# A change to a kernel

A Trainium2 kernel in Tile. Each change is traced through the code before it is run; then its result is given, and at the end why.

## The inputs

From the reference program:

~~~python
D_MODEL = 1024
BATCH = 1
SEQ = 1024
DEPTH = 1
EXPAND = 2
D_MIX = EXPAND * D_MODEL
RET_WIDTH = D_MIX // 2
MLA_WIDTH = D_MIX - RET_WIDTH
RET_V_DIM = 128
RET_QK_DIM = 64
RET_HEADS = RET_WIDTH // RET_V_DIM
MLA_V = 128
MLA_NOPE = 64
MLA_ROPE = 32
MLA_HEADS = MLA_WIDTH // MLA_V
Q_LORA = 384
KV_LORA = 256
CHUNK = 128
Q_BLOCK = 128
ROPE_BASE = 10000.0
EPS = 1e-6
SPLIT_SIZES = (
    RET_HEADS * RET_QK_DIM,
    RET_HEADS * RET_QK_DIM,
    RET_WIDTH,
    RET_WIDTH,
    Q_LORA,
    KV_LORA,
    MLA_ROPE,
    MLA_WIDTH,
)
D_IN = sum(SPLIT_SIZES)
kernel_name = "hybrid_retention_mla_block"
_drawn_inputs = setup_inputs
def setup_inputs(seed: int = 0) -> dict:
    key = jax.random.key(seed)
    ks = jax.random.split(key, 24)
    f32 = jnp.float32
    def nrm(k, shape, scale):
        return jax.random.normal(k, shape, f32) * scale
    def gain(k, shape):
        return 1.0 + 0.02 * jax.random.normal(k, shape, f32)
    x = jax.random.normal(ks[0], (BATCH, SEQ, D_MODEL), f32)
    c = jax.random.normal(ks[1], (BATCH, D_MODEL), f32)
    offsets = jax.random.randint(ks[2], (BATCH, 1), 0, 4096, dtype=jnp.int32)
    positions = jnp.arange(SEQ, dtype=jnp.int32)[None, :] + offsets
    heads = np.arange(RET_HEADS, dtype=np.float32)
    base_logit = jnp.asarray(np.log(2.0 ** (5.0 + heads) - 1.0), f32)
    return {
        "x": x,
        "c": c,
        "positions": positions,
        "norm_w": gain(ks[3], (D_MODEL,)),
        "w_ada": nrm(ks[4], (D_MODEL, 3 * D_MODEL), 0.2 * D_MODEL ** -0.5),
        "b_ada": nrm(ks[5], (3 * D_MODEL,), 0.02),
        "w_in": nrm(ks[6], (D_MODEL, D_IN), D_MODEL ** -0.5),
        "ret_decay_logit_fwd": base_logit + 0.1 * jax.random.normal(ks[7], (RET_HEADS,), f32),
        "ret_decay_logit_bwd": base_logit + 0.1 * jax.random.normal(ks[8], (RET_HEADS,), f32),
        "ret_gn_w": gain(ks[9], (RET_HEADS, RET_V_DIM)),
        "q_norm_w": gain(ks[10], (Q_LORA,)),
        "w_uq": nrm(ks[11], (Q_LORA, MLA_HEADS * (MLA_NOPE + MLA_ROPE)), Q_LORA ** -0.5),
        "kv_norm_w": gain(ks[12], (KV_LORA,)),
        "w_ukv": nrm(ks[13], (KV_LORA, MLA_HEADS * (MLA_NOPE + MLA_V)), KV_LORA ** -0.5),
        "qn_nope_w": gain(ks[14], (MLA_NOPE,)),
        "qn_rope_w": gain(ks[15], (MLA_ROPE,)),
        "kn_nope_w": gain(ks[16], (MLA_NOPE,)),
        "kn_rope_w": gain(ks[17], (MLA_ROPE,)),
        "mla_out_norm_w": gain(ks[18], (MLA_WIDTH,)),
        "w_out": nrm(ks[19], (D_MIX, D_MODEL), D_MIX ** -0.5),
    }
def setup_inputs(seed=0):
    import zlib
    import numpy as np
    out = dict(_drawn_inputs(seed))
    spreads = {}
    factors = {'norm_w': 8.0,
     'b_ada': 3.923,
     'ret_gn_w': 8.0,
     'q_norm_w': 8.0,
     'kv_norm_w': 8.0,
     'qn_nope_w': 8.0,
     'qn_rope_w': 8.0,
     'kn_nope_w': 8.0,
     'kn_rope_w': 8.0,
     'mla_out_norm_w': 8.0}
    for name, (base, spread) in spreads.items():
        noise = np.random.default_rng([zlib.crc32(name.encode()), seed]).standard_normal(out[name].shape)
        drawn = base * np.exp(spread * noise) if base else spread * noise
        out[name] = __import__('jax').numpy.asarray(drawn.astype(out[name].dtype))
    for name, factor in factors.items():
        out[name] = (out[name] * factor).astype(out[name].dtype)
    return out
~~~

## The kernel

This version passes the check below. Parts that the changes do not touch are left out, as marked.

~~~python
from contextlib import ExitStack
import numpy as np
import concourse.bass as bass
import concourse.tile as tile
from concourse import mybir
from concourse.masks import make_identity
F32 = mybir.dt.float32
F32R = mybir.dt.float32r
I32 = mybir.dt.int32
AF = mybir.ActivationFunctionType
ALU = mybir.AluOpType
AX = mybir.AxisListType
PSUM = bass.MemoryType.PSUM
DRAM = bass.MemoryType.DRAM
P = 128
D = 1024
S = 1024
KT = D // P
NT = S // P
H = 8
QL = 384
KL = 256
EPS = 1e-6
MAGIC = 12582912.0
def body(tc, I, O):
    nc = tc.nc
    V, A, G, T, SY = nc.vector, nc.scalar, nc.gpsimd, nc.tensor, nc.sync
    top = ExitStack()
    const = top.enter_context(tc.tile_pool(name="const", bufs=1))
    dram = top.enter_context(tc.tile_pool(name="dram", bufs=1, space=DRAM))
    def ctile(name, cols, dt=F32):
        return const.tile([P, cols], dt, name=name, tag=name)
    sm_in = ctile("small", SMALL_N)
    SY.dma_start(out=sm_in, in_=I["small"])
    pos_i = ctile("pos", NT, I32)
    A.dma_start(out=pos_i, in_=I["pos"])
    (c_sb, nw, bada, lgt, gnw, qnw, kvnw, qk96, rw, monw, rowc, invf, rel) = (
        sm_in[:, o:o + n] for o, n in SMALL.values())
    rel = rel.rearrange("p (a b) -> p a b", a=3)
    ident = ctile("ident", P)
    make_identity(nc, ident)
    ones = ctile("ones", 1)
    V.memset(ones, 1.0)
    neghalf = ctile("neghalf", 24)
    V.memset(neghalf, -0.5)
    epst = ctile("epst", 24)
    V.memset(epst, EPS)
    def rstd(out, ms, n):
        e = const.tile([P, 24], F32, name="rs_e", tag="rs_e", bufs=3)
        G.tensor_tensor(out=e[:, :n], in0=ms, in1=epst[:, :n], op=ALU.add)
        G.tensor_tensor(out=out, in0=e[:, :n], in1=neghalf[:, :n], op=ALU.pow)
    def mm3(out, lh, ll, rh, rl, first, last, **kw):
        T.matmul(out, lh, rh, start=first, stop=False, **kw)
        T.matmul(out, lh, rl, start=False, stop=False, **kw)
        T.matmul(out, ll, rh, start=False, stop=last, **kw)
    p_lat = None
    s_h = ExitStack()
    s_ring = ExitStack()
    p_h = s_h.enter_context(tc.tile_pool(name="ph", bufs=1, side="left", reuse_waits="tile"))
    p_ring = s_ring.enter_context(tc.tile_pool(name="ring", bufs=7, side="right", reuse_waits="tile"))
    def split(raw, shape, tag_h="wh", tag_l="wl", pool=None, eng=G):
        pool = pool or p_ring
        n = raw.shape[1]
        hi = pool.tile([P, n], F32R, name=tag_h, tag=tag_h)
        lo = pool.tile([P, n], F32R, name=tag_l, tag=tag_l)
        A.copy(out=hi, in_=raw)
        eng.tensor_tensor(out=lo, in0=raw, in1=hi, op=ALU.subtract)
        return hi.rearrange(*shape[0], **shape[1]), lo.rearrange(*shape[0], **shape[1])
    def wpage(src, n, k, pool=None, tag="wr", bufs=2):
        raw = (pool or p_ring).tile([P, n], F32, name="wr", tag=tag, bufs=bufs)
        SY.dma_start(out=raw, in_=src)
        return split(raw, (("p (k n) -> p k n",), {"k": k}))
    ps1 = ExitStack()
    pp = ps1.enter_context(tc.tile_pool(name="ps1", bufs=1, space=PSUM, reuse_waits="tile"))
    def acc(n=512):
        return pp.tile([P, n], F32, name="acc", tag="acc", bufs=NACC)
    def sm(n=512):
        return pp.tile([P, n], F32, name="sm", tag="sm", bufs=8 - NACC)
    hh = [p_h.tile([P, S], F32R, name=f"hh{k}", tag=f"hh{k}") for k in range(KT)]
    hl = [p_h.tile([P, S], F32R, name=f"hl{k}", tag=f"hl{k}") for k in range(KT)]
    modg = ctile("modg", KT)
    s_w = [None] * KT
    ts_ = lambda t: slice(t * P, (t + 1) * P)
    rts = ExitStack()
    p_rc = rts.enter_context(tc.tile_pool(name="rc", bufs=1, side="left", reuse_waits="tile"))
    st = ExitStack()
    p_st = st.enter_context(tc.tile_pool(name="start", bufs=1, side="left", reuse_waits="tile"))
    sc_col = ctile("sc_col", KT)
    A.activation(sc_col, c_sb, AF.Silu)
    sc = p_ring.tile([P, D], F32, name="sc", tag="wh")
    def bcast_row(dst, r):
        for half in range(2):
            ps = sm()
            for q in range(4):
                t = half * 4 + q
                T.matmul(ps[:, ts_(q)], r[:, t:t + 1].broadcast_to([P, P]), ident, start=True, stop=True)
            A.copy(out=dst[:, half * 512:(half + 1) * 512], in_=ps)
    bcast_row(sc, sc_col)
    xn = p_st.tile([P, KT, S], F32, name="xn", tag="xn")
    r_x = ctile("r_x", NT)
    msq = ctile("msq", NT)
    def wa_tile(f, pool, tag, bufs):
        wa = pool.tile([P, D], F32, name="wa", tag=tag, bufs=bufs)
        SY.dma_start(out=wa, in_=I["w_ada"][f])
        return wa
    ld = {}
    def load(*what):
        for kind, n in what:
            src = {"s": I["w_ada"][KT + n], "b": I["w_ada"][n], "x": I["x"][ts_(n)], "w": I["w_ret"][0][n % 4]}[kind]
            if kind == "w":
                t_ = p_ring.tile([P, D], F32, name="wr", tag="wr", bufs=2)
            elif kind == "x" and n in WLX:
                t_ = p_ring.tile([P, D], F32, name="xl", tag="wl")
            else:
                t_ = p_st.tile([P, D], F32, name="x", tag="xw", bufs=XW)
            SY.dma_start(out=t_, in_=src)
            ld[kind, n] = t_
    def x_tile(t, bank):
# ... lines 119 to 125 left out
        V.tensor_scalar(out=msq[:, t:t + 1], in0=msq[:, t:t + 1], scalar1=1.0 / D, scalar2=EPS, op0=ALU.mult, op1=ALU.add)
        G.tensor_tensor(out=r_x[:, t:t + 1], in0=msq[:, t:t + 1], in1=neghalf[:, 0:1], op=ALU.pow)
        V.tensor_scalar(out=x_, in0=x_, scalar1=r_x[:, t:t + 1], scalar2=None, op0=ALU.mult)
        for z in range(2):
            ps = bank()
            for q in range(4):
                T.transpose(ps[:, ts_(q)], x_[:, ts_(4 * z + q)], ident)
            dst, src = xn[:, 4 * z:4 * z + 4, ts_(t)], ps.rearrange("p (a b) -> p a b", a=4)
            if z == 0:
# ... lines 135 to 139 left out
    V.scalar_tensor_tensor(out=c1, in0=bada[:, KT:2 * KT], scalar=1.0, in1=nw, op0=ALU.add, op1=ALU.mult)
    def modulation(k):
        mp = p_st.tile([P, 2], F32, name="mp", tag="mp", bufs=3)
        for i, kind in enumerate("sb"):
            wa = ld[kind, k]
            V.scalar_tensor_tensor(out=wa, in0=wa, scalar=1.0, in1=sc, op0=ALU.mult, op1=ALU.mult,
                                   accum_out=mp[:, i:i + 1])
        b1 = p_st.tile([P, 2], F32, name="b1", tag="b1", bufs=3)
        V.scalar_tensor_tensor(out=b1[:, 0:1], in0=mp[:, 0:1], scalar=nw[:, k:k + 1], in1=c1[:, k:k + 1],
                               op0=ALU.mult, op1=ALU.add)
        V.tensor_tensor(out=b1[:, 1:2], in0=mp[:, 1:2], in1=bada[:, k:k + 1], op=ALU.add)
        b1s[k] = b1
    def features(k, half):
        sl = slice(half * 512, half * 512 + 512)
        A.activation(xn[:, k, sl], xn[:, k, sl], AF.Identity, bias=b1s[k][:, 1:2], scale=b1s[k][:, 0:1])
        i0 = A.copy(out=hh[k][:, sl], in_=xn[:, k, sl])
        V.tensor_tensor(out=hl[k][:, sl], in0=xn[:, k, sl], in1=hh[k][:, sl], op=ALU.subtract)
        return i0
    w0, acc0 = [], []
    def w_page(j):
        w0.append(split(ld["w", j], (("p (k n) -> p k n",), {"k": 2}), eng=V))
    def products(k, lo, hi):
        wh, wl = w0[k // 2]
        for t in range(lo, hi):
            mm3(acc0[t], hh[k][:, ts_(t)], hl[k][:, ts_(t)], wh[:, k % 2], wl[:, k % 2], k == 0, k == KT - 1)
    rtmp = p_ring.tile([P, 4, NT, 32], F32, name="rtmp", tag="wh")
    load(*(("x", t) for t in range(4)), ("s", 0), ("b", 0), ("w", 0), *(("x", t) for t in range(4, 8)))
# ... lines 167 to 174 left out
    for t in range(4, 8):
        x_tile(t, sm)
    acc0 += [sm() for _ in range(4)]
    for k in range(KT):
        if k:
            modulation(k)
        if k % 2 == 0 and k + 2 < KT:
            load(("w", k // 2 + 1))
        if 3 <= k + 2 < KT:
            load(("s", k + 2), ("b", k + 2))
        if k and k % 2 == 0:
            w_page(k // 2)
        for half in range(2):
# ... lines 188 to 194 left out
    V.scalar_tensor_tensor(out=lt[0], in0=lgt, scalar=-1.0, in1=lgt, op0=ALU.mult, op1=ALU.max)
    A.activation(lt[1], lt[0], AF.Exp, scale=-1.0)
    V.tensor_scalar(out=lt[2], in0=lt[1], scalar1=2.0, scalar2=None, op0=ALU.add)
    V.reciprocal(out=lt[2], in_=lt[2])
    V.tensor_tensor(out=lt[1], in0=lt[1], in1=lt[2], op=ALU.mult)
    V.tensor_tensor(out=lt[2], in0=lt[1], in1=lt[1], op=ALU.mult)
    V.memset(lt[3], 1.0 / 17.0)
    for m in (15, 13, 11, 9, 7, 5, 3, 1):
        V.tensor_tensor(out=lt[3], in0=lt[3], in1=lt[2], op=ALU.mult)
        V.tensor_scalar(out=lt[3], in0=lt[3], scalar1=1.0 / m, scalar2=None, op0=ALU.add)
    V.tensor_tensor(out=lt[3], in0=lt[3], in1=lt[1], op=ALU.mult)
    V.tensor_scalar(out=lt[4], in0=lgt, scalar1=0.0, scalar2=None, op0=ALU.min)
    V.scalar_tensor_tensor(out=lg, in0=lt[3], scalar=-2.0, in1=lt[4], op0=ALU.mult, op1=ALU.add)
    lgs = ctile("lgs", H)
    V.tensor_copy(out=lgs[0:64], in_=lg[0:64, 0:8])
    V.tensor_copy(out=lgs[64:128], in_=lg[64:128, 8:16])
    gch = ctile("gch", H)
    A.activation(gch, lgs, AF.Exp, scale=128.0)
    kfac = const.tile([P, H, 2], F32, name="kfac", tag="kfac")
    A.activation(kfac[:, :, 0], lg[:, 0:8], AF.Exp, scale=rowc[:, 0:1])
    A.activation(kfac[:, :, 1], lg[:, 8:16], AF.Exp, scale=rowc[:, 1:2])
    V.tensor_scalar(out=kfac, in0=kfac, scalar1=0.125, scalar2=None, op0=ALU.mult)
    qfac = p_rc.tile([P, H, P], F32, name="qfac", tag="qfac")
    mask = p_rc.tile([P, H, P], F32, name="mask", tag="mask")
    after = ExitStack()
    after.enter_context(tc.issue_after(x_last.ins))
    for h in range(H):
        A.activation(qfac[:, h], rel[:, 2], AF.Exp, scale=lgs[:, h:h + 1])
        mt = p_st.tile([P, P], F32, name="mt", tag="mt", bufs=2)
        m2 = p_st.tile([P, P], F32, name="m2", tag="m2", bufs=1)
        V.tensor_scalar(out=m2, in0=rel[:, 1], scalar1=lg[:, 8 + h:9 + h], scalar2=None, op0=ALU.mult)
        V.scalar_tensor_tensor(out=mt, in0=rel[:, 0], scalar=lg[:, h:h + 1], in1=m2, op0=ALU.mult, op1=ALU.add)
        A.activation(mask[:, h], mt, AF.Exp)
    after.close()
    V.tensor_scalar(out=mask, in0=mask, scalar1=0.125, scalar2=None, op0=ALU.mult)
    Cr = const.tile([P, NT, 32], F32, name="Cr", tag="Cr")
    Sr = const.tile([P, NT, 32], F32, name="Sr", tag="Sr")
    posf = ctile("posf", NT)
    V.tensor_copy(out=posf, in_=pos_i)
    ang, nn, nh, yy = (rtmp[:, j] for j in range(4))
    V.tensor_tensor(out=ang, in0=invf.unsqueeze(1).broadcast_to([P, NT, 32]),
                    in1=posf.unsqueeze(2).broadcast_to([P, NT, 32]), op=ALU.mult)
    def rnd(out, in_, scale, magic):
        V.tensor_scalar(out=out, in0=in_, scalar1=scale, scalar2=magic, op0=ALU.mult, op1=ALU.add)
        V.tensor_scalar(out=out, in0=out, scalar1=-magic, scalar2=None, op0=ALU.add)
    def axpy(n, cst):
        V.scalar_tensor_tensor(out=yy, in0=n, scalar=-cst, in1=yy, op0=ALU.mult, op1=ALU.add)
    rnd(nn, ang, float(np.float32(1 / (2 * np.pi))), MAGIC)
    rnd(nh, nn, 1.0, MAGIC * 4096.0)
    V.tensor_tensor(out=nn, in0=nn, in1=nh, op=ALU.subtract)
    rest, parts = TWO_PI, []
    for bits in (9, 21, 33):
        cst = np.floor(rest * 2.0 ** bits) / 2.0 ** bits
        parts.append(float(cst))
        rest -= cst
    parts.append(float(np.float32(rest)))
    V.tensor_copy(out=yy, in_=ang)
    for cst in parts:
# ... lines 253 to 258 left out
    V.tensor_scalar(out=yy, in0=yy, scalar1=PI_IN, scalar2=-PI_IN, op0=ALU.min, op1=ALU.max)
    after = tc.issue_after(x_last.ins)
    after.__enter__()
    A.activation(Sr, yy, AF.Sin)
    V.scalar_tensor_tensor(out=nn, in0=yy, scalar=-1.0, in1=yy, op0=ALU.mult, op1=ALU.max)
    V.tensor_scalar(out=nn, in0=nn, scalar1=-1.0, scalar2=HALF_PI, op0=ALU.mult, op1=ALU.add)
    A.activation(Cr, nn, AF.Sin)
    after.__exit__(None, None, None)
    st.close()
    p_ret = rts.enter_context(tc.tile_pool(name="ret", bufs=1, side="left", reuse_waits="tile"))
    retD = dram.tile([H, P, S], F32, name="retD")
    mgD = dram.tile([H, P, S], F32, name="mgD")
    rbuf = [p_ret.tile([P, 8, 64], F32, name=f"rb{i}", tag=f"rb{i}") for i in range(2)]
    qz = [[p_ret.tile([P, 2, P], F32R, name=f"qz{n}{i}", tag=f"qz{n}{i}") for n in "hl"] for i in range(2)]
    for z_ in qz:
        for b_ in z_:
            G.memset(b_.bitcast(F32), 0.0)
    for g in range(4):
        w = w0 if g == 0 else [wpage(I["w_ret"][g][j], 1024, 2) for j in range(4)]
        vv = []
        ST = p_ret.tile([P, NT, 2, P], F32, name="ST", tag="ST")
        sT = [None] * NT
        qdT = [None] * NT
        for t in range(NT):
            if g == 0 and t < NB0:
                ps = acc0[t]
            else:
                ps = acc()
                for k in range(KT):
                    wh, wl = w[k // 2]
                    mm3(ps, hh[k][:, ts_(t)], hl[k][:, ts_(t)], wh[:, k % 2], wl[:, k % 2], k == 0, k == KT - 1)
            v_ = p_ret.tile([P, 2, P], F32, name="v", tag="v", bufs=9)
            A.copy(out=v_.rearrange("p h d -> p (h d)"), in_=ps[:, 256:512])
            vv.append(v_)
            xq = ps[:, 0:256]
            if g == 0 and NACC <= t < NB0:
                xq = p_ret.tile([P, 256], F32, name="xq", tag="o", bufs=5)
                A.copy(out=xq, in_=ps[:, 0:256])
            xq = xq.rearrange("p (a d) -> p a d", d=32)
            t1 = p_ret.tile([P, 4, 2, 32], F32, name="t1", tag="t1", bufs=2)
            t2 = p_ret.tile([P, 4, 2, 32], F32, name="t2", tag="t2", bufs=2)
            V.tensor_tensor(out=t1.rearrange("p a b d -> p (a b) d"), in0=xq,
                            in1=Cr[:, t:t + 1].broadcast_to([P, 8, 32]), op=ALU.mult)
            V.tensor_tensor(out=t2.rearrange("p a b d -> p (a b) d"), in0=xq,
                            in1=Sr[:, t:t + 1].broadcast_to([P, 8, 32]), op=ALU.mult)
            r_ = rbuf[t % 2]
            rv = r_.rearrange("p (a z) d -> p a z d", z=2)[:, :, 0].rearrange("p a (b d) -> p a b d", b=2)
            G.tensor_tensor(out=rv[:, :, 0], in0=t1[:, :, 0], in1=t2[:, :, 1], op=ALU.subtract)
            G.tensor_tensor(out=rv[:, :, 1], in0=t1[:, :, 1], in1=t2[:, :, 0], op=ALU.add)
            V.tensor_copy(out=r_[:, 1:6:2], in_=r_[:, 0:5:2])
            kd = p_ret.tile([P, 2, 2, 64], F32, name="kd", tag="kd", bufs=2)
            V.tensor_tensor(out=kd, in0=r_[:, 4:7:2].unsqueeze(2).broadcast_to([P, 2, 2, 64]),
                            in1=kfac[:, 2 * g:2 * g + 2].unsqueeze(3).broadcast_to([P, 2, 2, 64]), op=ALU.mult)
            tp = sm(384)
            for h in range(2):
                T.transpose(tp[:, ts_(h)], r_[:, 2 * h:2 * h + 2].rearrange("p a b -> p (a b)"), ident)
            T.transpose(tp[:, ts_(2)], r_[:, 5:7].rearrange("p a b -> p (a b)"), ident)
            qdT_ = p_ret.tile([P, 2, P], F32, name="qdT", tag="qdT", bufs=8)
            V.tensor_tensor(out=qdT_, in0=tp[:, 0:256].rearrange("p (a b) -> p a b", a=2),
                            in1=qfac[:, 2 * g:2 * g + 2], op=ALU.mult)
            kTh, kTl = (p_ret.tile([P, P], F32R, name=f"kT{n}", tag=f"kT{n}", bufs=1) for n in "hl")
            A.copy(out=kTh, in_=tp[:, 256:384])
            V.tensor_tensor(out=kTl, in0=tp[:, 256:384], in1=kTh, op=ALU.subtract)
            qh_, ql_ = qz[t % 2]
            for h in range(2):
                hs = slice(64 * h, 64 * h + 64)
                A.copy(out=qh_[hs, h], in_=tp[hs, ts_(h)])
                V.tensor_tensor(out=ql_[hs, h], in0=tp[hs, ts_(h)], in1=qh_[hs, h], op=ALU.subtract)
            scp = sm(256)
            mm3(scp, kTh, kTl, qh_.rearrange("p a b -> p (a b)"), ql_.rearrange("p a b -> p (a b)"), True, True)
            sT_ = p_ret.tile([P, 2, P], F32, name="sT", tag="sT", bufs=8)
            V.tensor_tensor(out=sT_, in0=scp.rearrange("p (h d) -> p h d", h=2), in1=mask[:, 2 * g:2 * g + 2],
                            op=ALU.mult)
            sT[t], qdT[t] = sT_, qdT_
            kv = sm(256)
            for h in range(2):
                T.matmul(kv[:, ts_(h)], kd[:, h].rearrange("p a b -> p (a b)"), v_[:, h], start=True, stop=True)
            kvv = kv.rearrange("p (h d) -> p h d", h=2)
            if t < NT - 1:
                if t == 0:
                    V.tensor_copy(out=ST[0:64, 1], in_=kvv[0:64])
                else:
                    for h in range(2):
                        V.scalar_tensor_tensor(out=ST[0:64, t + 1, h], in0=ST[0:64, t, h],
                                               scalar=gch[0:64, 2 * g + h:2 * g + h + 1], in1=kvv[0:64, h],
                                               op0=ALU.mult, op1=ALU.add)
            if t > 0:
                A.copy(out=ST[64:128, t - 1], in_=kvv[64:128])
        for t in range(NT - 2, 0, -1):
            for h in range(2):
                V.scalar_tensor_tensor(out=ST[64:128, t - 1, h], in0=ST[64:128, t, h],
                                       scalar=gch[64:128, 2 * g + h:2 * g + h + 1], in1=ST[64:128, t - 1, h],
                                       op0=ALU.mult, op1=ALU.add)
        wg = [wpage(I["w_rg"][g][j], 1024, 4) for j in range(2)]
        sg = p_ret.tile([P, 2, S], F32, name="sg", tag="sg")
        for h in range(2):
            for half in range(2):
                ps = acc()
                for k in range(KT):
                    wh, wl = wg[k // 4]
                    rh = hh[k][:, half * 512:half * 512 + 512]
                    rl = hl[k][:, half * 512:half * 512 + 512]
                    mm3(ps, wh[:, k % 4, ts_(h)], wl[:, k % 4, ts_(h)], rh, rl, k == 0, k == KT - 1)
                A.activation(sg[:, h, half * 512:half * 512 + 512], ps, AF.Silu)
        for half in range(2):
            mv = p_ret.tile([P, 4, 2, 2], F32, name="mv", tag="mv", bufs=2)
            ob = []
            for q in range(4):
                t = half * 4 + q
                op = sm(256)
                lo, hi = (64, 128) if t == 0 else (0, 64) if t == NT - 1 else (0, 128)
                for h in range(2):
                    T.matmul(op[:, ts_(h)], sT[t][:, h], vv[t][:, h], start=True, stop=False)
                    T.matmul(op[:, ts_(h)], qdT[t][lo:hi, h], ST[lo:hi, t, h], start=False, stop=True)
                o_ = p_ret.tile([P, 2, P], F32, name="o", tag="o", bufs=5)
                A.copy(out=o_.rearrange("p h d -> p (h d)"), in_=op)
                for h in range(2):
                    bs = p_ret.tile([P, 6], F32, name="bs", tag="bs", bufs=4)
                    V.bn_stats(out=bs, in_=o_[:, h])
                    V.bn_aggr(out=mv[:, q, h], in_=bs)
                ob.append(o_)
            rst = p_ret.tile([P, 4, 2], F32, name="rst", tag="rst", bufs=2)
            rstd(rst.rearrange("p a b -> p (a b)"), mv[:, :, :, 1].rearrange("p a b -> p (a b)"), 8)
            for q in range(4):
                for h in range(2):
                    V.tensor_scalar(out=ob[q][:, h], in0=ob[q][:, h], scalar1=mv[:, q, h, 0:1],
                                    scalar2=rst[:, q, h:h + 1], op0=ALU.subtract, op1=ALU.mult)
            for h in range(2):
                tp = sm()
                for q in range(4):
                    T.transpose(tp[:, ts_(q)], ob[q][:, h], ident)
                ro = p_ret.tile([P, 512], F32, name="ro", tag="ro", bufs=2)
                V.scalar_tensor_tensor(out=ro, in0=tp, scalar=gnw[:, 2 * g + h:2 * g + h + 1],
                                       in1=sg[:, h, half * 512:half * 512 + 512], op0=ALU.mult, op1=ALU.mult)
                SY.dma_start(out=retD[2 * g + h, :, half * 512:half * 512 + 512], in_=ro)
    def mla_gate(n, pool, tag):
        wg = [wpage(I["w_mg"][n][j], 1024, 4) for j in range(2)]
        for h in range(2):
            for half in range(2):
                ps = acc()
                sl = slice(half * 512, half * 512 + 512)
                for k in range(KT):
                    wh, wl = wg[k // 4]
                    mm3(ps, wh[:, k % 4, ts_(h)], wl[:, k % 4, ts_(h)], hh[k][:, sl], hl[k][:, sl],
                        k == 0, k == KT - 1)
                mo = pool.tile([P, 512], F32, name=tag, tag=tag, bufs=2)
                A.activation(mo, ps, AF.Silu)
                A.dma_start(out=mgD[2 * n + h, :, sl], in_=mo)
    for n in range(MG0):
        mla_gate(n, p_ret, "ro")
    rts.close()
    s_ck, s_cq = ExitStack(), ExitStack()
    p_ck = s_ck.enter_context(tc.tile_pool(name="latk", bufs=1, side="right", reuse_waits="tile"))
    p_lat = s_cq.enter_context(tc.tile_pool(name="latq", bufs=1, side="right", reuse_waits="tile"))
    lw = ExitStack()
    p_lw = lw.enter_context(tc.tile_pool(name="latw", bufs=1, side="right", reuse_waits="tile"))
    cqh = [p_lat.tile([P, S], F32R, name=f"cqh{j}", tag=f"cqh{j}") for j in range(3)]
    cql = [p_lat.tile([P, S], F32R, name=f"cql{j}", tag=f"cql{j}") for j in range(3)]
    ckh = [p_ck.tile([P, S], F32R, name=f"ckh{j}", tag=f"ckh{j}") for j in range(2)]
    ckl = [p_ck.tile([P, S], F32R, name=f"ckl{j}", tag=f"ckl{j}") for j in range(2)]
    mtab = {}
    for i, (nm, tab) in enumerate((("Cq", Cr), ("Sq", Sr), ("Ck", Cr), ("Sk", Sr))):
        m = p_lat.tile([P, NT, 2, 16], F32, name=nm, tag=nm)
        w_ = rw[:, 32 * (i // 2):32 * (i // 2) + 32].rearrange("p (a d) -> p a d", a=2)
        V.tensor_tensor(out=m, in0=tab[:, :, 0:32:2].unsqueeze(2).broadcast_to([P, NT, 2, 16]),
                        in1=w_.unsqueeze(1).broadcast_to([P, NT, 2, 16]), op=ALU.mult)
        mtab[nm] = m
    krp = p_lat.tile([P, NT, 2, 16], F32, name="krp", tag="krp")
    def mla_rope(out, x, Ct, St, n, pool):
        t1 = pool.tile([P, n, 2, 16], F32, name=f"rp1_{n}", tag=f"rp1_{n}", bufs=2)
        t2 = pool.tile([P, n, 2, 16], F32, name=f"rp2_{n}", tag=f"rp2_{n}", bufs=2)
        V.tensor_tensor(out=t1, in0=x, in1=Ct.unsqueeze(1).broadcast_to([P, n, 2, 16]), op=ALU.mult)
        V.tensor_tensor(out=t2, in0=x, in1=St.unsqueeze(1).broadcast_to([P, n, 2, 16]), op=ALU.mult)
        G.tensor_tensor(out=out[:, :, 0], in0=t1[:, :, 0], in1=t2[:, :, 1], op=ALU.subtract)
        G.tensor_tensor(out=out[:, :, 1], in0=t1[:, :, 1], in1=t2[:, :, 0], op=ALU.add)
    def gate_column():
        sc2 = p_lw.tile([P, D], F32, name="sc2", tag="sc2")
        bcast_row(sc2, sc_col)
        for k in range(KT):
            wa = wa_tile(16 + k, p_lw, "wa", 1)
            V.scalar_tensor_tensor(out=wa, in0=wa, scalar=1.0, in1=sc2, op0=ALU.mult, op1=ALU.mult,
                                   accum_out=modg[:, k:k + 1])
        V.tensor_tensor(out=modg, in0=modg, in1=bada[:, 16:24], op=ALU.add)
    for unit in range(2):
# ... lines 443 to 446 left out
        for half in range(2):
            nrm = []
            if unit == 0 and half == 1:
                gate_column()
            for q in range(4):
                t = half * 4 + q
                ps = acc(n)
                for k in range(KT):
                    wh, wl = w[k // 2]
                    mm3(ps, hh[k][:, ts_(t)], hl[k][:, ts_(t)], wh[:, k % 2], wl[:, k % 2], k == 0, k == KT - 1)
                np_ = len(parts_)
                ss = p_lw.tile([P, 2], F32, name="ss", tag="ss", bufs=2)
                for i, (c0, c1) in enumerate(parts_):
                    jk = p_lw.tile([P, 384], F32, name="jk", tag="jk", bufs=1)
# ... lines 461 to 463 left out
                rr = p_lw.tile([P, 2], F32, name="rr", tag="rr", bufs=2)
                G.tensor_tensor(out=rr[:, :np_], in0=ss[:, :np_], in1=neghalf[:, :np_], op=ALU.pow)
                a_ = p_lw.tile([P, 384], F32, name="cn", tag="cn", bufs=6)
# ... lines 467 to 469 left out
                if unit == 1:
                    mla_rope(krp[:, t:t + 1], a_[:, 256:288].rearrange("p (n a d) -> p n a d", n=1, a=2),
                             mtab["Ck"][:, t], mtab["Sk"][:, t], 1, p_lw)
                nrm.append(a_)
            for j in range(len(his)):
                tp = sm()
                for q in range(4):
                    T.transpose(tp[:, ts_(q)], nrm[q][:, ts_(j)], ident)
                sl = slice(half * 512, half * 512 + 512)
                A.activation(his[j][:, sl], tp, AF.Copy, scale=wts[:, j:j + 1])
                V.scalar_tensor_tensor(out=los[j][:, sl], in0=tp, scalar=wts[:, j:j + 1], in1=his[j][:, sl],
                                       op0=ALU.mult, op1=ALU.subtract)
    for n in range(MG0, 4):
        mla_gate(n, p_lat, "mo")
    lw.close()
    xyD = dram.tile([KT, P, S], F32, name="xyD")
    so = ExitStack()
    p_o = so.enter_context(tc.tile_pool(name="reto", bufs=1, side="right", reuse_waits="tile"))
    ohl = [[p_o.tile([P, S], F32R, name=f"o{n}{k}", tag=f"o{n}{k}") for n in "hl"] for k in range(2)]
    raws = [p_o.tile([P, S], F32, name="wro", tag="wro", bufs=2) for _ in range(2)]
    s_h.close()
    p_o2 = so.enter_context(tc.tile_pool(name="reto2", bufs=1, side="left", reuse_waits="tile"))
    ohl += [[p_o2.tile([P, S], F32R, name=f"o{n}{k}", tag=f"o{n}{k}") for n in "hl"] for k in range(2, KT)]
    oh, ol = zip(*ohl)
    for k in range(KT):
        raw = raws[k] if k < 2 else p_o.tile([P, S], F32, name="wro", tag="wro", bufs=2)
        SY.dma_start(out=raw, in_=retD[k])
        A.copy(out=oh[k], in_=raw)
        eng = V if k % 2 == 0 else G
        eng.tensor_tensor(out=ol[k], in0=raw, in1=oh[k], op=ALU.subtract)
    for f in range(KT):
        wh, wl = wpage(I["w_out"][f][0], 1024, KT)
        for z in range(2):
            sl = slice(z * 512, z * 512 + 512)
            ps = acc() if z == 0 else sm()
            for k in range(KT):
                mm3(ps, wh[:, k], wl[:, k], oh[k][:, sl], ol[k][:, sl], k == 0, k == KT - 1)
            xt = p_o2.tile([P, 512], F32, name="xt", tag="xt", bufs=4)
            SY.dma_start(out=xt, in_=I["xT"][f][:, sl])
            V.scalar_tensor_tensor(out=xt, in0=ps, scalar=modg[:, f:f + 1], in1=xt, op0=ALU.mult, op1=ALU.add)
            A.dma_start(out=xyD[f][:, sl], in_=xt)
# ... lines 511 to 517 left out
    p_v = s_v.enter_context(tc.tile_pool(name="pv", bufs=1, side="left", reuse_waits="tile"))
    p_qk = s_qk.enter_context(tc.tile_pool(name="pqk", bufs=1, side="left", reuse_waits="tile"))
    p_uw = s_uw.enter_context(tc.tile_pool(name="uw", bufs=1, side="left", reuse_waits="tile"))
    vall = p_v.tile([P, H, S], F32, name="vall", tag="vall")
    sqa = p_v.tile([P, S], F32, name="sqa", tag="sqa")
    q4 = [p_qk.tile([P, 4, H, 96], F32, name=f"q4{i}", tag=f"q4{i}") for i in range(2)]
    k4 = [p_qk.tile([P, 4, H, 96], F32, name=f"k4{i}", tag=f"k4{i}") for i in range(2)]
    qs = [q4[t // 4][:, t % 4] for t in range(NT)]
    ks = [k4[t // 4][:, t % 4] for t in range(NT)]
    for t in range(NT):
        ss = p_uw.tile([P, 24], F32, name="ss2", tag="ss2", bufs=2)
        for z in range(2):
            ps = acc(384)
            for j in range(3):
                wh, wl = wuq[j]
                c_ = slice(384 * z, 384 * z + 384)
                mm3(ps, cqh[j][:, ts_(t)], cql[j][:, ts_(t)], wh[:, 0, c_], wl[:, 0, c_], j == 0, j == 2)
            hs = slice(4 * z, 4 * z + 4)
            pv_ = ps.rearrange("p (h d) -> p h d", h=4)
            A.copy(out=qs[t][:, hs], in_=pv_)
            sq = p_ring.tile([P, 4, 96], F32, name="sq2", tag="wr", bufs=2)
# ... lines 539 to 541 left out
        ps = acc()
        for j in range(2):
            wh, wl = wkv[j][0]
            mm3(ps, ckh[j][:, ts_(t)], ckl[j][:, ts_(t)], wh[:, 0, 0:512], wl[:, 0, 0:512], j == 0, j == 1)
        pk = ps.rearrange("p (h d) -> p h d", h=8)
        A.copy(out=ks[t][:, :, 0:64], in_=pk)
        sq = p_ring.tile([P, H, 64], F32, name="sq3", tag="wr", bufs=2)
        A.activation(sq, pk, AF.Square, scale=0.125)
        V.tensor_reduce(out=ss[:, 8:16], in_=sq, op=ALU.add, axis=AX.X)
        V.tensor_scalar(out=ss[:, 0:16], in0=ss[:, 0:16], scalar1=EPS, scalar2=None, op0=ALU.add)
        V.tensor_scalar(out=ss[:, 16:24], in0=ss[:, 16:24], scalar1=2.0, scalar2=EPS, op0=ALU.mult, op1=ALU.add)
        rr = p_uw.tile([P, 24], F32, name="rr2", tag="rr2", bufs=2)
# ... lines 554 to 564 left out
    p_hd = s_hd.enter_context(tc.tile_pool(name="hd", bufs=2, side="left", reuse_waits="tile"))
    sc_ = 96.0 ** -0.5
    def hd_pair(nm):
        return (p_hd.tile([P, S], F32R, name=nm + "h", tag=nm + "h"), p_hd.tile([P, S], F32R, name=nm + "l", tag=nm + "l"))
    def prep(h, bank):
        ops = {}
        def tr(nm, src, col, half):
            def go():
                if half == 0:
                    ops[nm] = hd_pair(nm)
                hi, lo = ops[nm]
                tp = bank()
                for q in range(4):
                    T.transpose(tp[0:96, ts_(q)], src[half * 4 + q][:, h], ident)
                sl = slice(half * 512, half * 512 + 512)
                A.activation(hi[0:96, sl], tp[0:96], AF.Copy, scale=qk96[0:96, col:col + 1])
                V.scalar_tensor_tensor(out=lo[0:96, sl], in0=tp[0:96], scalar=qk96[0:96, col:col + 1],
                                       in1=hi[0:96, sl], op0=ALU.mult, op1=ALU.subtract)
            return go
        def vsplit():
            vh = p_at.tile([P, S], F32R, name="vh", tag="vh", bufs=2)
            vl = p_at.tile([P, S], F32R, name="vl", tag="vl", bufs=2)
            A.copy(out=vh, in_=vall[:, h])
            G.tensor_tensor(out=vl, in0=vall[:, h], in1=vh, op=ALU.subtract)
            ops["v"] = (vh, vl)
        return ops, [tr("k", ks, 1, 0), tr("k", ks, 1, 1), tr("q", qs, 0, 0), tr("q", qs, 0, 1), vsplit]
    early = []
    def early_scores(i):
        (qh, ql), (kh, kl) = cur["q"], cur["k"]
        pr, st_ = early_pr[i], const.tile([P, 8], F32, name="ste", tag="ste", bufs=2)
        halves = []
        for half in range(2):
            sl = slice(half * 512, half * 512 + 512)
            ps = sm()
            mm3(ps, qh[0:96, ts_(i)], ql[0:96, ts_(i)], kh[0:96, sl], kl[0:96, sl], True, True)
            V.tensor_reduce(out=st_[:, half:half + 1], in_=ps, op=ALU.max, axis=AX.X)
            halves.append((ps, sl))
        V.tensor_scalar(out=st_[:, 2:3], in0=st_[:, 0:1], scalar1=st_[:, 1:2], scalar2=-sc_, op0=ALU.max, op1=ALU.mult)
        for half, (ps, sl) in enumerate(halves):
            A.activation(pr[:, sl], ps, AF.Exp, bias=st_[:, 2:3], scale=sc_, accum_out=st_[:, 3 + half:4 + half])
        V.tensor_tensor(out=st_[:, 5:6], in0=st_[:, 3:4], in1=st_[:, 4:5], op=ALU.add)
        V.reciprocal(out=st_[:, 6:7], in_=st_[:, 5:6])
        G.tensor_scalar(out=pr, in0=pr, scalar1=st_[:, 6:7], scalar2=0.0, op0=ALU.mult, op1=ALU.add)
        early.append(pr)
    early_pr = [p_hd.tile([P, S], F32, name="epr", tag="q" + nm) for nm in "hl"]
    cur, todo = prep(0, sm)
    for p_ in todo[:4]:
        p_()
    for z, c0, n, h0 in ((0, 512, 256, 0), (1, 0, 512, 2), (1, 512, 256, 6)):
        if h0 in EARLY:
            early_scores(EARLY.index(h0))
        for t in range(NT):
            ps = acc(n)
            for j in range(2):
                wh, wl = wkv[j][z]
                mm3(ps, ckh[j][:, ts_(t)], ckl[j][:, ts_(t)], wh[:, 0, c0:c0 + n], wl[:, 0, c0:c0 + n], j == 0, j == 1)
            A.copy(out=vall[:, h0:h0 + n // P, ts_(t)], in_=ps.rearrange("p (h d) -> p h d", d=P))
    s_ck.close()
# ... lines 623 to 625 left out
    p_at = at.enter_context(tc.tile_pool(name="att", bufs=1, side="right", reuse_waits="tile"))
    pps = at.enter_context(tc.tile_pool(name="ps2", bufs=2, space=PSUM, reuse_waits="tile"))
    todo[4]()
    def pt_bank():
        return pps.tile([P, 512], F32, name="pt", tag="pt", bufs=PT)
    def scores(ops, i):
        (qh, ql), (kh, kl) = ops["q"], ops["k"]
        sp = pps.tile([P, S], F32, name="sp", tag="sp")
        for half in range(2):
            sl = slice(half * 512, half * 512 + 512)
            mm3(sp[:, sl], qh[0:96, ts_(i)], ql[0:96, ts_(i)], kh[0:96, sl], kl[0:96, sl], True, True)
        st_ = p_at.tile([P, 4], F32, name="st", tag="st", bufs=4)
        V.tensor_reduce(out=st_[:, 0:1], in_=sp, op=ALU.max, axis=AX.X)
        V.tensor_scalar(out=st_[:, 1:2], in0=st_[:, 0:1], scalar1=-sc_, scalar2=None, op0=ALU.mult)
        pr = p_at.tile([P, S], F32, name="pr", tag="pr", bufs=2 + SKEW)
        A.activation(pr, sp, AF.Exp, bias=st_[:, 1:2], scale=sc_, accum_out=st_[:, 2:3])
        V.reciprocal(out=st_[:, 3:4], in_=st_[:, 2:3])
        G.tensor_scalar(out=pr, in0=pr, scalar1=st_[:, 3:4], scalar2=0.0, op0=ALU.mult, op1=ALU.add)
        return pr
    pbuf = {}
    def turn(pr, i):
        if i % 2 == 0:
            pbuf["h"] = [p_at.tile([P, 4, 256], F32R, name="ph", tag="ph", bufs=4) for _ in range(2)]
            pbuf["l"] = [p_at.tile([P, 4, 256], F32R, name="pl", tag="pl", bufs=4) for _ in range(2)]
        ph, pl = pbuf["h"], pbuf["l"]
        c_ = slice((i % 2) * P, (i % 2) * P + P)
        for half in range(2):
            tp = pt_bank()
            for q in range(4):
                T.transpose(tp[:, ts_(q)], pr[:, ts_(half * 4 + q)], ident)
            tv = tp.rearrange("p (a b) -> p a b", a=4)
            A.copy(out=ph[half][:, :, c_], in_=tv)
            V.tensor_tensor(out=pl[half][:, :, c_], in0=tv, in1=ph[half][:, :, c_], op=ALU.subtract)
    def values(ops, h, i):
        vh, vl = ops["v"]
        ph, pl = pbuf["h"], pbuf["l"]
        po = pps.tile([P, 256], F32, name="po", tag="po", bufs=PO)
        for j in range(NT):
            mm3(po, vh[:, ts_(j)], vl[:, ts_(j)], ph[j // 4][:, j % 4], pl[j // 4][:, j % 4], j == 0, j == NT - 1)
        sl = slice(256 * (i // 2), 256 * (i // 2) + 256)
        if h < H - 1:
            A.copy(out=vall[:, h, sl], in_=po)
            return
        sq = p_at.tile([P, 256], F32, name="sqh", tag="sqh", bufs=2)
        A.activation(sq, po, AF.Square)
        V.scalar_tensor_tensor(out=vall[:, h, sl], in0=po, scalar=monw[:, h:h + 1], in1=last["mg"][:, sl],
                               op0=ALU.mult, op1=ALU.mult)
        hi, lo = last["uh"]
        A.copy(out=hi[:, sl], in_=vall[:, h, sl])
        V.tensor_tensor(out=lo[:, sl], in0=vall[:, h, sl], in1=hi[:, sl], op=ALU.subtract)
        V.tensor_tensor(out=sqa[:, sl], in0=sqa[:, sl], in1=sq, op=ALU.add)
    def head_end(h):
        if h == 0:
            A.activation(sqa, vall[:, h], AF.Square)
        elif h < H - 1:
            sq = p_at.tile([P, S], F32, name="sqh", tag="sqh", bufs=2)
            G.tensor_tensor(out=sq, in0=vall[:, h], in1=vall[:, h], op=ALU.mult)
            G.tensor_tensor(out=sqa, in0=sqa, in1=sq, op=ALU.add)
        if h < H - 1:
            mg = p_at.tile([P, S], F32, name="mg", tag="mg", bufs=2)
            SY.dma_start(out=mg, in_=mgD[h])
            V.tensor_scalar(out=mg, in0=mg, scalar1=monw[:, h:h + 1], scalar2=None, op0=ALU.mult)
            G.tensor_tensor(out=vall[:, h], in0=vall[:, h], in1=mg, op=ALU.mult)
    uh, w3, last = {}, {}, {}
    def usplit(h, hi, lo, eng):
        def go():
            A.copy(out=hi, in_=vall[:, h])
            eng.tensor_tensor(out=lo, in0=vall[:, h], in1=hi, op=ALU.subtract)
            uh[h] = (hi, lo)
        return go
    def w3page(f):
        def go():
            raw = p_at.tile([P, D], F32, name="mg", tag="mg", bufs=2)
            SY.dma_start(out=raw, in_=I["w_out"][f][1])
            hi, lo = w3h[:, f % 3], w3l[:, f % 3]
            A.copy(out=hi, in_=raw)
            G.tensor_tensor(out=lo, in0=raw, in1=hi, op=ALU.subtract)
            w3[f] = (hi, lo)
        return go
    def last_begin():
        last["mg"] = p_at.tile([P, S], F32, name="mg", tag="mg", bufs=2)
        SY.dma_start(out=last["mg"], in_=mgD[H - 1])
    heads, queue = {0: cur}, []
    for n in range(H * NT + SKEW):
        h, i = divmod(n, NT)
        if n < H * NT:
            if i == 0 and h + 1 < H:
                heads[h + 1], todo = prep(h + 1, pt_bank)
            elif i == 0:
                u3h = p_qk.tile([P, 3, S], F32R, name="u3h", tag="q40")
                u3l = p_qk.tile([P, 3, S], F32R, name="u3l", tag="q41")
                w3h = p_qk.tile([P, 3, D], F32R, name="w3h", tag="k40")
                w3l = p_qk.tile([P, 3, D], F32R, name="w3l", tag="k41")
                todo = [w3page(0), usplit(0, *hd_pair("k"), G), usplit(1, *hd_pair("q"), V), w3page(1),
                        usplit(2, u3h[:, 0], u3l[:, 0], V), usplit(3, u3h[:, 1], u3l[:, 1], G)]
                last_begin()
                uh[H - 1] = last["uh"] = (u3h[:, 2], u3l[:, 2])
            pr = early[n] if n < len(EARLY) else scores(heads[h], i)
        if n >= SKEW:
            lh, li, lp = queue.pop(0)
            turn(lp, li)
            if li % 2:
# ... lines 728 to 730 left out
        if n < H * NT:
            for at_, go in zip(PREP_0 if h == 0 else PREP_AT if h + 1 < H else range(1, NT), todo):
                if at_ == i:
                    go()
            queue.append((h, i, pr))
    usplit(4, p_at.tile([P, S], F32R, name="vh", tag="vh", bufs=2), p_at.tile([P, S], F32R, name="vl", tag="vl", bufs=2), G)()
    usplit(5, *hd_pair("k"), G)()
    usplit(6, *hd_pair("q"), V)()
    rb3 = sqa
    def branch_norm():
        ssq = pps.tile([P, 256], F32, name="po", tag="po", bufs=PO)
# ... lines 742 to 744 left out
        V.tensor_scalar(out=ms3, in0=ssq[:, 0:NT], scalar1=1.0 / 1024, scalar2=EPS, op0=ALU.mult, op1=ALU.add)
        r3 = ctile("r3", NT)
        G.tensor_tensor(out=r3, in0=ms3, in1=neghalf[:, :NT], op=ALU.pow)
        for z in range(2):
            ps = pt_bank()
            for q in range(4):
                t = 4 * z + q
                T.matmul(ps[:, ts_(q)], r3[:, t:t + 1].broadcast_to([P, P]), ident, start=True, stop=True)
            A.copy(out=rb3[:, z * 512:z * 512 + 512], in_=ps)
    for f in range(KT):
# ... lines 755 to 757 left out
        if f == KT - 1:
            out = [pt_bank()[:, 0:256] for _ in range(3)] + [pps.tile([P, 256], F32, name="po", tag="po", bufs=PO)]
        elif f % 3 == 2:
            out = [pt_bank(), pt_bank()]
        else:
            ys = pps.tile([P, S], F32, name="sp", tag="sp")
# ... lines 764 to 766 left out
        for y, sl in zip(out, cols):
            for k in range(H):
                uh_, ul_ = uh[k]
                mm3(y, hi[:, ts_(k)], lo[:, ts_(k)], uh_[:, sl], ul_[:, sl], k == 0, k == H - 1)
        if f == 0:
            branch_norm()
        for y, sl in zip(out, cols):
            xt = p_at.tile([P, n], F32, name="pl", tag="pl", bufs=4)
            SY.dma_start(out=xt, in_=xyD[f][:, sl])
            yt = p_at.tile([P, n], F32, name="pr", tag="pr", bufs=2 + SKEW)
            V.tensor_tensor(out=yt, in0=y, in1=rb3[:, sl], op=ALU.mult)
            V.scalar_tensor_tensor(out=xt, in0=yt, scalar=modg[:, f:f + 1], in1=xt, op0=ALU.mult, op1=ALU.add)
            SY.dma_start(out=O["out"][ts_(f), sl], in_=xt)
    at.close()
    s_hd.close()
    s_qk.close()
    s_v.close()
    top.close()
SMALL, SMALL_N = {}, 0
for _n, _w in (("c", KT), ("norm_w", KT), ("b_ada", 24), ("logits", 16), ("gn_w", H), ("q_norm_w", 3), ("kv_norm_w", 2),
               ("qk96", 2), ("rope_w", 64), ("mla_out_norm_w", H), ("rowc", 8), ("invf", 32), ("rel", 3 * P)):
    SMALL[_n] = (SMALL_N, _w)
    SMALL_N += _w
PT, PO, SKEW = 3, 1, 2
PREP_AT = (0, 1, 3, 5, 6)
PREP_0 = (2, 4, 5, 6, 6)
NB0, NACC, XW = 8, 4, 8
WLX = (6, 7)
XDVE, KACT = (3, 6), 1
MG0 = 2
EARLY = (2, 6)
TWO_PI = 2 * np.pi
PI_IN = 3.1415925
HALF_PI = float(np.float32(np.pi / 2))
def layout(x, c, positions, norm_w, w_ada, b_ada, w_in, ret_decay_logit_fwd, ret_decay_logit_bwd, ret_gn_w,
           q_norm_w, w_uq, kv_norm_w, w_ukv, qn_nope_w, qn_rope_w, kn_nope_w, kn_rope_w, mla_out_norm_w, w_out):
    col = lambda a: np.ascontiguousarray(a.reshape(-1, P).T)
    i = np.arange(P, dtype=np.float32)
    a = {}
    a["x"] = x[0]
    a["xT"] = x[0].T.reshape(KT, P, S)
    a["c"] = col(c[0])
    a["pos"] = col(positions[0])
    a["norm_w"] = col(norm_w)
    a["b_ada"] = col(b_ada)
    a["w_ada"] = w_ada.T.reshape(24, P, D)
    a["logits"] = np.broadcast_to(np.concatenate([ret_decay_logit_fwd, ret_decay_logit_bwd]), (P, 16))
    a["gn_w"] = ret_gn_w.T
# ... lines 815 to 831 left out
    a["rel"] = rel.reshape(P, 3 * P)
    a["small"] = np.concatenate([a.pop(n) for n in SMALL], 1)
    q, k, v, g = (w_in[:, s:e] for s, e in ((0, 512), (512, 1024), (1024, 2048), (2048, 3072)))
    cq, ckv, mg = w_in[:, 3072:3456], w_in[:, 3456:3744], w_in[:, 3744:]
# ... lines 836 to 847 left out
    a["w_out"] = w_out.reshape(2, KT, P, KT, P).transpose(3, 0, 2, 1, 4).reshape(KT, 2, P, D)
    return {n: np.ascontiguousarray(m) for n, m in a.items()}
def kernel(**inputs):
    import concourse.bacc as bacc
    from concourse.bass_utils import run_bass_kernel_spmd
    arrays = layout(**{n: np.asarray(a) for n, a in inputs.items()})
    nc = bacc.Bacc("TRN2", target_bir_lowering=False, num_devices=1)
    ins = {n: nc.dram_tensor(n, a.shape, mybir.dt.from_np(a.dtype), kind="ExternalInput").ap()
           for n, a in arrays.items()}
    outs = {"out": nc.dram_tensor("out", (D, S), F32, kind="ExternalOutput").ap()}
    with tile.TileContext(nc, schedule_with_timeline_sim=True) as tc:
        body(tc, ins, outs)
    r = run_bass_kernel_spmd(nc, [arrays], core_ids=[0])
    return np.ascontiguousarray(r.results[0]["out"].T)[None]
~~~

## The check

Each version is built for the chip and then run in the instruction-level simulator with its race detector on. The run must end, and the outputs must be finite and agree with the reference within bounds. A version can fail by a data race, a semaphore race, a deadlock, NaN or inf, wrong values, a read of memory that it has not written, or a refusal by the build. The simulator fills memory that was never written with NaN and refuses most reads of bytes that still belong to an earlier tile. Tile gives a tile its slot at its first write; tiles of one tag take their slots in the order in which the code first writes them, while other ready work may be reordered; a deadlock over slots is found when the kernel is built. The race detector takes semaphore waits and drains, with what follows from them, as order. Queue order serves between TensorE's matmuls and transposes, except in the row-tile case below; on another engine it does not order a compute instruction's write after an earlier compute instruction's read, whatever the distance. It also counts as data races, when nothing orders them, two engines on one PSUM bank and 32-partition quadrant, reads included; two matmuls from different row tiles of one tiling mode into one bank and quadrant; and two Pool instructions in which different Q7 cores both read or both write the same 16 partitions, the cores being counted from each operand's start partition. A wait on an engine's compute instruction covers its earlier compute instructions. Most reads of SBUF or PSUM bytes last written under another tensor's name are refused, padding included.

## Change 1, to the kernel above

~~~diff
--- before.py
+++ after.py
@@ -52,7 +52,7 @@
     def mm3(out, lh, ll, rh, rl, first, last, **kw):
         T.matmul(out, lh, rh, start=first, stop=False, **kw)
         T.matmul(out, lh, rl, start=False, stop=False, **kw)
-        T.matmul(out, ll, rh, start=False, stop=last, **kw)
+        return T.matmul(out, ll, rh, start=False, stop=last, **kw)
     p_lat = None
     s_h = ExitStack()
     s_ring = ExitStack()
@@ -273,6 +273,10 @@
     for z_ in qz:
         for b_ in z_:
             G.memset(b_.bitcast(F32), 0.0)
+    pending = []
+    def turn_outputs(last):
+        with tc.issue_after(last.ins):
+            pending.pop(0)()
     for g in range(4):
         w = w0 if g == 0 else [wpage(I["w_ret"][g][j], 1024, 2) for j in range(4)]
         vv = []
@@ -286,7 +290,9 @@
                 ps = acc()
                 for k in range(KT):
                     wh, wl = w[k // 2]
-                    mm3(ps, hh[k][:, ts_(t)], hl[k][:, ts_(t)], wh[:, k % 2], wl[:, k % 2], k == 0, k == KT - 1)
+                    last = mm3(ps, hh[k][:, ts_(t)], hl[k][:, ts_(t)], wh[:, k % 2], wl[:, k % 2], k == 0, k == KT - 1)
+                if pending and t == PEND:
+                    turn_outputs(last)
             v_ = p_ret.tile([P, 2, P], F32, name="v", tag="v", bufs=9)
             A.copy(out=v_.rearrange("p h d -> p (h d)"), in_=ps[:, 256:512])
             vv.append(v_)
@@ -351,16 +357,17 @@
                                        op0=ALU.mult, op1=ALU.add)
         wg = [wpage(I["w_rg"][g][j], 1024, 4) for j in range(2)]
         sg = p_ret.tile([P, 2, S], F32, name="sg", tag="sg")
-        for h in range(2):
+        def gate(h):
             for half in range(2):
                 ps = acc()
                 for k in range(KT):
                     wh, wl = wg[k // 4]
                     rh = hh[k][:, half * 512:half * 512 + 512]
                     rl = hl[k][:, half * 512:half * 512 + 512]
-                    mm3(ps, wh[:, k % 4, ts_(h)], wl[:, k % 4, ts_(h)], rh, rl, k == 0, k == KT - 1)
+                    last = mm3(ps, wh[:, k % 4, ts_(h)], wl[:, k % 4, ts_(h)], rh, rl, k == 0, k == KT - 1)
                 A.activation(sg[:, h, half * 512:half * 512 + 512], ps, AF.Silu)
-        for half in range(2):
+            return last
+        def outputs(half):
             mv = p_ret.tile([P, 4, 2, 2], F32, name="mv", tag="mv", bufs=2)
             ob = []
             for q in range(4):
@@ -383,14 +390,21 @@
                 for h in range(2):
                     V.tensor_scalar(out=ob[q][:, h], in0=ob[q][:, h], scalar1=mv[:, q, h, 0:1],
                                     scalar2=rst[:, q, h:h + 1], op0=ALU.subtract, op1=ALU.mult)
-            for h in range(2):
-                tp = sm()
-                for q in range(4):
-                    T.transpose(tp[:, ts_(q)], ob[q][:, h], ident)
-                ro = p_ret.tile([P, 512], F32, name="ro", tag="ro", bufs=2)
-                V.scalar_tensor_tensor(out=ro, in0=tp, scalar=gnw[:, 2 * g + h:2 * g + h + 1],
-                                       in1=sg[:, h, half * 512:half * 512 + 512], op0=ALU.mult, op1=ALU.mult)
-                SY.dma_start(out=retD[2 * g + h, :, half * 512:half * 512 + 512], in_=ro)
+            def finish():
+                for h in range(2):
+                    tp = sm()
+                    for q in range(4):
+                        T.transpose(tp[:, ts_(q)], ob[q][:, h], ident)
+                    ro = p_ret.tile([P, 512], F32, name="ro", tag="ro", bufs=2)
+                    V.scalar_tensor_tensor(out=ro, in0=tp, scalar=gnw[:, 2 * g + h:2 * g + h + 1],
+                                           in1=sg[:, h, half * 512:half * 512 + 512], op0=ALU.mult, op1=ALU.mult)
+                    SY.dma_start(out=retD[2 * g + h, :, half * 512:half * 512 + 512], in_=ro)
+            pending.append(finish)
+        gate(0)
+        outputs(0)
+        last = gate(1)
+        turn_outputs(last)
+        outputs(1)
     def mla_gate(n, pool, tag):
         wg = [wpage(I["w_mg"][n][j], 1024, 4) for j in range(2)]
         for h in range(2):
@@ -399,8 +413,10 @@
                 sl = slice(half * 512, half * 512 + 512)
                 for k in range(KT):
                     wh, wl = wg[k // 4]
-                    mm3(ps, wh[:, k % 4, ts_(h)], wl[:, k % 4, ts_(h)], hh[k][:, sl], hl[k][:, sl],
-                        k == 0, k == KT - 1)
+                    last = mm3(ps, wh[:, k % 4, ts_(h)], wl[:, k % 4, ts_(h)], hh[k][:, sl], hl[k][:, sl],
+                               k == 0, k == KT - 1)
+                if pending and h:
+                    turn_outputs(last)
                 mo = pool.tile([P, 512], F32, name=tag, tag=tag, bufs=2)
                 A.activation(mo, ps, AF.Silu)
                 A.dma_start(out=mgD[2 * n + h, :, sl], in_=mo)
@@ -794,6 +810,7 @@
 WLX = (6, 7)
 XDVE, KACT = (3, 6), 1
 MG0 = 2
+PEND = 1
 EARLY = (2, 6)
 TWO_PI = 2 * np.pi
 PI_IN = 3.1415925
~~~

### Trace

1. The diff, in order.
 - `mm3` now returns its third `T.matmul`.
 - A list `pending` and `turn_outputs(last)` appear before the group loop; the latter pops a function and runs it under `tc.issue_after(last.ins)`.
 - In the projection loop the last product is kept, and at `t == PEND` a pending function runs. It touches PSUM tag `sm`, `ro`, `sg`, `gnw` and `retD`.
 - The gate loop becomes `gate(h)`, writing `sg[:, h]` through `acc` banks and returning its last matmul.
 - The output loop becomes `outputs(half)`, whose tail moves into a nested `finish()`: transposes of `ob`, a product with `gnw` and `sg`, and a DMA into `retD`. `finish` is appended to `pending`.
 - The new sequence is `gate(0)`, `outputs(0)`, `gate(1)`, `turn_outputs`, `outputs(1)`.
 - `mla_gate` keeps its last product and runs a pending function when `h` is 1.
 - `PEND = 1` is added.

2. Operand legality of the moved work. The transposes still write an `sm` PSUM tile and read SBUF `ob` and `ident`. The vector product reads one PSUM tensor, `tp`, and one SBUF tensor, `sg`, and writes SBUF `ro`. The DMA goes from SBUF to DRAM. The Trainium skill's PSUM page permits a VectorE instruction one PSUM tensor input, and `gnw[...]` is a pointer scalar. Engines and memories are legal.

3. Is `last` always bound and usable? In group 0 the condition `g == 0 and t < NB0` with `NB0 = 8` takes the `acc0` branch for all eight t, so nothing is read there. In groups 1 to 3, at t = 1, k runs 0..7 and `last` is the k = 7 third product. `gate(h)` binds its own local. The later body line `uh, w3, last = {}, {}, {}` rebinds the name before `last_begin` or `values` runs, so those closures see the dictionary. The name closes.

4. Does `issue_after` make a cycle? The edge runs from each traced TensorE instruction of `finish` to an already traced matmul on the same engine. Nothing that the matmul needs comes from `finish`: in group 1 it needs weights, `hh`/`hl` and an `acc` slot; in `gate(1)` it needs `wg`, `hh`/`hl` and an `acc` slot; `finish` takes no `acc` slot. No cycle arises from the edge.

5. Slots of tag `o`, `bufs=5`. For group 0, t = 4..7 use `xq` in that tag and are read before `outputs(0)`. `outputs(0)` takes four, which stay live until `finish` transposes them. `gate(1)` takes none. `turn_outputs` traces those transposes, and only then does `outputs(1)` ask for four more: one free, then the others as the first four are released. These four stay live until t = 1 of the next group, where `g == 0` is false and no `xq` tile of tag `o` is taken. The next `outputs(0)` follows that release. For group 3, `mla_gate(0)` releases them at h = 1, half 0, before `rts.close()`. The tag closes.

6. Slots of `sg`, one buffer, and the `ST`, `v`, `sT`, `qdT` tags. The pending `finish` of group 0 runs at t = 1 of group 1, before the line `sg = p_ret.tile(...)` of group 1, so the first write of the new `sg` comes after the traced last reader of the old. The matmuls that read `ST`, `vv`, `sT` and `qdT` stay in `outputs`, before the next group's tiles. `ro` has two buffers and each is freed by its DMA; `mo` shares that tag in `mla_gate` and is taken after `turn_outputs`. No slot wait closes on itself here.

7. Which values does a deferred `finish` read? Inside it, `h` and `q` are its own locals, and `half` and `ob` belong to the particular call of `outputs`. The names `sg` and `g` belong to `body`, where `for g in range(4)` rebinds `g`. Python resolves such a name when the function runs, not when it is defined. `sg` is still group 0's at t = 1 of group 1, as step 6 found. What is `g` there?

8. Run by hand. Group 0: `outputs(0)` appends a function, `gate(1)` follows, and `turn_outputs` runs it with g = 0: `retD[0]` and `retD[1]`, columns 0:512, correct. `outputs(1)` appends a function for columns 512:1024 and nothing runs it in group 0. Group 1, t = 1: the pop runs with g = 1, so `retD[2 * g + h, :, half * 512:half * 512 + 512]` names `retD[2]` and `retD[3]`, columns 512:1024, and `gnw[:, 2 * g + h:...]` takes columns 2 and 3. The data are those of heads 0 and 1.

9. Middle and last trips. Group 1's second half goes at g = 2 to `retD[4]`, `retD[5]`. Group 2's goes at g = 3 to `retD[6]`, `retD[7]`. Group 3's runs from `mla_gate(0)`, with g still 3, and goes to `retD[6]`, `retD[7]` again, over group 2's. The double write is between DMAs on one DRAM tile that Tile tracks, so it is ordered.

10. Coverage of `retD`. First halves: all eight heads. Second halves written: heads 2 to 7. Heads 0 and 1, columns 512:1024, have no writer: no other printed line stores to `retD`, and the omitted ranges named in the listing lie outside the retention loop. The reader is `SY.dma_start(out=raw, in_=retD[k])` for k = 0 and 1, over the whole `[P, S]` page. Half of each page is DRAM in a fresh `dram` tile that nothing has written.

11. What that read returns. The fill is NaN. `A.copy(out=oh[k], in_=raw)` and the subtraction would carry it into `oh[0]`, `ol[0]`, and the w_out products would spread it over all output columns 512:1024. Heads 2 to 5 would also hold finite but misplaced data, which is a later and lesser fault.

12. Remaining place: `mla_gate` for n = 1 and for the `p_lat` calls sees an empty `pending`, since `turn_outputs` popped the one entry at n = 0, h = 1, half 0. It closes.

13. Weighing. Slots, edges and operands hold. The late binding of `g` is certain on every schedule and leaves `retD[0]` and `retD[1]`, second half, unwritten before the page load reads them. The first event is that read of never-written DRAM; NaN in the sums would follow from it, and the misplaced heads come from the late binding itself. The forecast is a failure by reading unwritten memory, with NaN as the neighbouring description of the same fault.

Verdict before the run: it reads memory that it has not written, or goes out of bounds (chance of passing: 2 in 100).

### Result

The version produced NaN or inf.

~~~text
NonfiniteError: retD_748 has 65536 nan elements, 50%
~~~

## Why change 1 failed

Another version passed the same check. Against the failing version:

~~~diff
--- before.py
+++ after.py
@@ -390,7 +390,7 @@
                 for h in range(2):
                     V.tensor_scalar(out=ob[q][:, h], in0=ob[q][:, h], scalar1=mv[:, q, h, 0:1],
                                     scalar2=rst[:, q, h:h + 1], op0=ALU.subtract, op1=ALU.mult)
-            def finish():
+            def finish(g=g, sg=sg):
                 for h in range(2):
                     tp = sm()
                     for q in range(4):
~~~

The fault is the late binding of `g` in `finish()`. Each group's second-half function is left in `pending`; for group 0 it runs at `t == PEND` of group 1, after `for g in range(4)` has set `g` to 1. Then `SY.dma_start(out=retD[2 * g + h, ...], in_=ro)` stores heads 0 and 1 into `retD[2]` and `retD[3]`, scaled by the `gnw` columns of heads 2 and 3.

No store reaches `retD[0]` and `retD[1]`, columns 512:1024. The load `SY.dma_start(out=raw, in_=retD[k])` reads a page of 128 × 1024 = 131072 elements, of which 128 × 512 = 65536 are unwritten NaN fill: the message's count and its 50%.

`def finish(g=g, sg=sg):` evaluates `g` at definition, so each function stores to its own heads, which is a cure. `g=g` does the work; `sg` was still the old group's tile at the pop. In the passing kernel the store ran inline under the current `g`.

The deciding rule is Python's name lookup, visible in the code. A chip would be harmed too: the DMA addresses are wrong in the program, so half of two pages holds stale DRAM and heads 2 to 5 get other heads' data in their second halves.

The trace in hindsight. Steps 7, 8 and 10 decided it: `g` is looked up when the function runs, group 0's second half goes to `retD[2]` and `retD[3]`, and two half pages have no writer. The message confirms this with 65536 of 131072 elements, reporting NaN at the unwritten read that step 13 placed first.

Step 6 is false where it says "`mo` shares that tag in `mla_gate` and is taken after `turn_outputs`": at n = 0, h = 0 takes two tiles of tag `ro` before the pop at h = 1. Each is freed by its own DMA to `mgD`, so the slot finding holds.

The repaired version passes, which settles the doubts over slots and `issue_after` edges when the kernel is built. The misplaced heads of steps 9 and 11 are a second effect of the same lookup, and the repair removes them.

To carry over. When an inline block in a loop becomes a function run in a later iteration, check each loop variable it reads for its value at the call, and check that every slice of the DRAM tile it stores to still gets a writer before the load.
